# A change to a kernel

A Trainium2 kernel in raw Bass. Each change is traced through the code before it is run; then its result is given, and at the end why.

## The inputs

From the reference program:

~~~python
D_MODEL = 1024
BATCH = 1
SEQ = 512
DEPTH = 1
D_MIX = D_MODEL
N_MIXERS = 4
GROUP_W = D_MIX // N_MIXERS
HEAD_DIM = 64
N_HEADS_G = GROUP_W // HEAD_DIM
SSD_STATE = 128
SSD_CONV = 4
SSD_CHUNK = 128
RWKV_DECAY_LORA = 32
RWKV_A_LORA = 32
RWKV_GATE_LORA = 64
RWKV_GN_EPS = 64e-5
GLA_DK = GROUP_W // 2
GLA_HEAD_K = GLA_DK // N_HEADS_G
GLA_GATE_LORA = 16
GLA_GATE_TAU = 16.0
GLA_CHUNK = 64
MLSTM_CONV = 4
MLSTM_CHUNK = 64
N_EXPERTS = 32
TOP_K = 4
D_EXPERT = D_MODEL
SWIGLU_LIMIT = 7.0
SWIGLU_ALPHA = 1.702
EXPERT_BLOCK = 128
PLE_DIM = 256
DEEPNORM_ALPHA = (2 * DEPTH) ** 0.25
DEEPNORM_BETA = (8 * DEPTH) ** -0.25
LN_EPS = 1e-5
NORM_EPS = 1e-5
SSD_SPLITS = (GROUP_W, GROUP_W, SSD_STATE, SSD_STATE, N_HEADS_G)
RWKV_SPLITS = (GROUP_W, GROUP_W, GROUP_W, RWKV_DECAY_LORA, RWKV_A_LORA, RWKV_GATE_LORA)
GLA_SPLITS = (GLA_DK, GLA_DK, GROUP_W, GLA_GATE_LORA, GROUP_W)
MLSTM_SPLITS = (GROUP_W, GROUP_W, GROUP_W, N_HEADS_G, N_HEADS_G, GROUP_W)
DEPTH_2 = 2
def setup_inputs(seed=0):
    out = dict(first_inputs(seed))
    for name, value in second_inputs(seed + 1).items():
        if name != "x":
            out[name + "_2"] = value
    return out
def setup_inputs(seed=0):
    import zlib
    import numpy as np
    out = dict(_drawn_inputs(seed))
    spreads = {}
    factors = {'mlstm_i_b': 8.0,
     'da_lambda_2': 3.295,
     'da_norm_g_2': 21.443,
     'hg_lb_fwd_2': 8.0,
     'hg_lb_bwd_2': 8.0,
     'hg_norm_g_2': 29.585,
     'conv_b_2': 6.618,
     'mem_2': 3.163,
     'w_mem_kv_2': 3.192}
    for name, (base, spread) in spreads.items():
        noise = np.random.default_rng([zlib.crc32(name.encode()), seed]).standard_normal(out[name].shape)
        drawn = base * np.exp(spread * noise) if base else spread * noise
        out[name] = __import__('jax').numpy.asarray(drawn.astype(out[name].dtype))
    for name, factor in factors.items():
        out[name] = (out[name] * factor).astype(out[name].dtype)
    return out
~~~

## The kernel

This version passes the check below. Parts that the changes do not touch are left out, as marked.

~~~python
from contextlib import ExitStack, contextmanager
import numpy as np
import concourse.bass as bass
from concourse import mybir
F32 = mybir.dt.float32
I32 = mybir.dt.int32
F32R = mybir.dt.float32r
ALU = mybir.AluOpType
ACT = mybir.ActivationFunctionType
AX = mybir.AxisListType
P = 128
S = 512
# ... lines 13 to 138 left out
        sems = [ctx.enter_context(nc.semaphore(n)) for n in names]
# ... lines 140 to 146 left out
        sems = [ctx.enter_context(nc.semaphore(n)) for n in names]
# ... lines 148 to 284 left out
NORM_SEMS = ["x_mean", "x_centred", "x_squared", "x_var", "x_root", "x_inverse", "x_spread", "x_scaled", "x_biased",
             "x_high", "x_low"]
EARLY_SEMS = ["e_summed", "e_shift", "e_prepared", "e_centred", "e_squared"]
# ... lines 288 to 325 left out
        mm = K.nc.tensor.matmul(out[32 * c:32 * c + 32, 0:P], weight, sq[:, c * P:(c + 1) * P], start=False, stop=stop)
    return mm
class Norm:
    def __init__(self, K, x, gain, bias, mu, spare, sq, root, sems, high=None, low=None):
# ... lines 330 to 442 left out
def last_norm(K, x, gain, bias, out):
    nc = K.nc
    with ExitStack() as ctx:
        sq = K.sb(ctx, "sq", [P, DT, S])
        root = K.sb(ctx, "root", [P, P])
        with stage(nc, *NORM_SEMS, "stored") as (block, *sems):
# ... lines 449 to 466 left out
def transposes(K, items):
    nc = K.nc
    with ExitStack() as ctx:
        bank = K.ps(ctx, "bank", [P, 4, NT, P])
        with stage(nc, "turned", "taken_v", "taken_a") as (block, turned, taken_v, taken_a):
            @block.tensor
            def _(pe):
                for n, (src, dst) in enumerate(items):
# ... lines 475 to 480 left out
                    mm.then_inc(turned, 1)
            @block.vector
            def _(dve):
                for n, (src, dst) in enumerate(items):
                    if n % 2 == 0:
                        dve.wait_ge(turned, n + 1)
                        nc.vector.tensor_copy(dst, bank[:, n % 4, 0:src.shape[1] // P, 0:src.shape[0]]).then_inc(taken_v, 1)
            @block.scalar
            def _(act):
                for n, (src, dst) in enumerate(items):
                    if n % 2 == 1:
                        act.wait_ge(turned, n + 1)
# ... lines 493 to 554 left out
def recurrences(K, U, gate_up, g, bonus, y, memory):
    nc = K.nc
    L = [slice(c * P, (c + 1) * P) for c in range(NT)]
# ... lines 558 to 563 left out
    with ExitStack() as ctx:
# ... lines 565 to 594 left out
        names = ["own", "a_own", "picked", "logit", "r_mean", "turned", "v_taken", "a_ready", "g_abs", "g_exp", "g_log", "rows_ready",
# ... lines 596 to 604 left out
        with stage(nc, *names, *MEMORY_SEMS) as (block, *sems):
            memory.signals(sems[len(names):])
            (own, a_own, picked, logit, r_mean, turned, v_taken, a_ready, g_abs, g_exp, g_log, rows_ready,
# ... lines 608 to 630 left out
            def _(pe):
# ... lines 632 to 640 left out
                def turn(n):
# ... lines 642 to 645 left out
                    mm.then_inc(turned, 1)
# ... lines 647 to 831 left out
            def _(act):
                step = Own(act, a_own)
                def turned_part(n):
                    act.wait_ge(turned, n + 1)
# ... lines 836 to 1142 left out
def opening(K, a, x, y, U, lora, gate_up, g, bonus):
    nc = K.nc
    L = [slice(c * P, (c + 1) * P) for c in range(NT)]
# ... lines 1146 to 1150 left out
    with ExitStack() as c1:
# ... lines 1152 to 1178 left out
        py, pz, pzt = ([G[:, 2 * f + i, :].rearrange("p (h t) -> p h t", t=P) for i in range(2)] for f in range(3))
# ... lines 1180 to 1191 left out
        names = ["x_in0", "x_in1", "cols_in", "const_in", "loaded0", "loaded1", "x_high", "x_low", "high_ready", "low_ready", "product",
                 "taken", "own", "a_own", "mixed", "th_ready", "lora_out", "gates", "g_taken", "kk_sq", "kk_sum", "kk_root", "diffs",
                 "exps", "rk", "rk_sum", "bonus_ready", "keys_ready", "turned", "taken_v", "taken_a", "paired", "masked", "ident_in",
                 "level_ready", "y_ready", "y_taken", "z_ready", "x_ready", "pk_made", "pk_masked", "rhs_ready", "rhs_taken", "sa_ready",
                 "sa_taken", "contrib", "started_ready", "chunk_done", "convolved", "active"]
        with stage(nc, *names) as (block, *sems):
            (x_in0, x_in1, cols_in, const_in, loaded0, loaded1, x_high, x_low, high_ready, low_ready, product,
             taken, own, a_own, mixed, th_ready, lora_out, gates, g_taken, kk_sq, kk_sum, kk_root, diffs,
             exps, rk, rk_sum, bonus_ready, keys_ready, turned, taken_v, taken_a, paired, masked, ident_in,
# ... lines 1201 to 1218 left out
            def _(pe):
# ... lines 1220 to 1258 left out
                def turn(n):
# ... lines 1260 to 1269 left out
                    mm.then_inc(turned, 1)
# ... lines 1271 to 1397 left out
            def _(act):
# ... lines 1399 to 1407 left out
                def after(n):
                    act.wait_ge(product, n + 1)
                    if n == U_TILES - 10:
                        act.wait_ge(bonus_ready, 1)
                        act.wait_ge(turned, 2)
# ... lines 1413 to 1426 left out
                def turned_part(n):
                    act.wait_ge(turned, n + 1)
# ... lines 1429 to 1487 left out
            def _(dve):
# ... lines 1489 to 1504 left out
                def turned_part(n):
                    dve.wait_ge(turned, n + 1)
# ... lines 1507 to 1525 left out
                def conv(i, back):
                    u, name, t = CONVS[i]
                    turn = U[:, GOG + i % 2, :]
                    if back == 0:
                        dve.wait_ge(taken, IN_ORDER.index(u) + 1)
                        dve.wait_ge(turned, 2)
# ... lines 1532 to 1670 left out
def arrival(K, a, x, y, gates, kept, saved, gain, bias):
    nc = K.nc
    with ExitStack() as ctx:
# ... lines 1674 to 1704 left out
        names = [f"loaded{r}" for r in range(3)] + ["first_split_h",
            "parts", "parts_taken", "router_in", "b_in", "b_split_h", "b_split_l", "zeroed", "stored", "y_split_h", "y_split_l", "w_split_h", "w_split_l", "product",
            "taken", "own", "logits", "shifted", "exps", "turned", "tokens", "x_in0", "x_in1", "x_summed"]
        with stage(nc, *names, *NORM_SEMS) as (block, *sems):
            loaded = sems[:3]
            (first_split_h, parts, parts_taken, router_in, b_in, b_split_h, b_split_l, zeroed, stored, y_split_h, y_split_l, w_split_h, w_split_l, product,
             taken, own, logits, shifted, exps, turned, tokens, x_in0, x_in1, x_summed) = sems[3:len(names)]
# ... lines 1712 to 1748 left out
            def _(pe):
# ... lines 1750 to 1780 left out
                def turn(k):
# ... lines 1782 to 1785 left out
                    mm.then_inc(turned, 1)
# ... lines 1787 to 1800 left out
            def _(act):
# ... lines 1802 to 1816 left out
                for k in range(DT):
                    act.wait_ge(turned, k + 1)
# ... lines 1819 to 1884 left out
def mixture(K, a, x, gates, kept, saved, gain, shift):
# ... lines 1886 to 1888 left out
    with ExitStack() as ctx:
# ... lines 1890 to 1900 left out
        before = K.sb(ctx, "before", [P, NT - 1, EXPERTS])
# ... lines 1902 to 1930 left out
        with stage(nc, *[f"loaded{r}" for r in range(RAW)], "mask_ready", "placed", "few_ready", "number_ready", "g_high", "copied", "gates_turned",
                   "gates_taken", "late_ready", "late_turned", "late_taken", "spilled", "counted", "cleared", "step_done", "down_in", "over_ready", "bias_in", "w_high", "w_low", "used", "relu", "sigmoid",
                   "h_ready", "own", "turned", "t_high", "t_low", "sel_ready", "slots_ready", "idx_ready", "gathered",
                   "x_turned", "rows_high", "rows_low", "y_ready", "scattered", "trash_ready", "ones_ready", "spared", "issued", "returned", "paid",
                   "down_made", "down_added", *REST_SEMS, *EMBED_SEMS, *NORM_SEMS) as (block, *sems):
            loaded = sems[:RAW]
            n_own = len(sems) - len(REST_SEMS) - len(EMBED_SEMS) - len(NORM_SEMS)
            (mask_ready, placed, few_ready, number_ready, g_high, copied, gates_turned, gates_taken, late_ready, late_turned, late_taken, spilled, counted,
             cleared, step_done, down_in, over_ready, bias_in, w_high, w_low, used, relu, sigmoid, h_ready, own, turned, t_high, t_low, sel_ready, slots_ready,
# ... lines 1940 to 2019 left out
            def _(pe):
# ... lines 2021 to 2033 left out
                def turn(e, c, first):
# ... lines 2035 to 2041 left out
                    mm.then_inc(turned, 1)
# ... lines 2043 to 2113 left out
            def _(act):
# ... lines 2115 to 2130 left out
                def turned_high(e, c):
                    act.wait_ge(turned, e * 2 + (c + 1))
# ... lines 2133 to 2389 left out
class Embedding:
    def __init__(self, K, ctx, sems, a, x, gain, bias, acc, bank, mu, spare):
# ... lines 2392 to 2410 left out
        (self.p_in, self.v_in, self.p_split_h, self.p_split_l, self.v_split_h, self.v_split_l, self.e_made, self.e_taken, self.turned, self.added,
# ... lines 2412 to 2425 left out
    def tensor(self, pe):
# ... lines 2427 to 2440 left out
        def turn(k):
# ... lines 2442 to 2447 left out
            mm.then_inc(self.turned, 1)
# ... lines 2449 to 2515 left out
    def vector(self, dve):
# ... lines 2517 to 2522 left out
        for k in range(DT):
            dve.wait_ge(self.turned, k + 1)
# ... lines 2525 to 2582 left out
def mixers(K, a, layer, x, cs, sn, gain, bias):
# ... lines 2584 to 2586 left out
    with ExitStack() as ctx:
# ... lines 2588 to 2593 left out
        with ExitStack() as c1:
# ... lines 2595 to 2604 left out
                        late["da_parts"] = K.sb(c2, "da_parts", [P, 2, H, S], F32R)
                    if name == "sums":
                        late["ahead_0"] = K.sb(c2, "ahead", [P, 2, D], F32R)
                    if name == "z0":
                        late["ahead_1"] = K.sb(c2, "ahead", [P, 2, D], F32R)
                    if name == "dv":
                        late["positions"] = K.sb(c2, "positions", [P, S], I32)
                quad[name] = K.sb(c1, name, [P, H, S])
            ends = K.sb(c1, "ends", [P, H, NT])
            lb = K.sb(c1, "lb", [P, 3, 2, H])
            eps = K.sb(c1, "eps", [P, 2])
            neglam = K.sb(c1, "neglam", [P, 2])
            pr = K.sb(c1, "pr", [64, 2])
            top = K.sb(c1, "top", [P, 2, 2])
            total = K.sb(c1, "total", [P, 2, 2])
            mtop = K.sb(c1, "mtop", [P, 2, 2])
            mtotal = K.sb(c1, "mtotal", [P, 2, 2])
            acc = K.ps(c1, "acc", [P, 2, 512])
            L = K.ps(c1, "lev", [P, 4, 512])
            X0 = K.mu
            X1 = K.spare
            kk = [quad["hff"], quad["hfb"]]
            q, b, att, vt, hout = quad["hq"], quad["sums"], quad["att"], quad["vt"], quad["hout"]
            z = [quad["z0"], quad["z1"], quad["z2"]]
            dq, dk, dv = quad["dq"], quad["dk"], quad["dv"]
            dvt, hgate, mx, dout = quad["hff"], quad["hfb"], quad["hq"], quad["sums"]
            prob, mem_kv, mout = quad["z0"], quad["vt"], quad["z1"]
            hsq, hsd, dsq = quad["z1"], quad["z2"][:, 0, :], quad["z2"][:, 0:2, :]
            dsd = quad["z2"][:, 2, :].rearrange("p (h t) -> p h t", t=P)
            xsq = [quad["z0"], quad["z1"]]
            dparts = late["da_parts"]
            ahead, given = K.ahead, 0 if K.ahead is None else FIRST_TILES
            queries = quad["hq"][:, :, :].rearrange("p h s -> p (h s)")
            totals = quad["sums"][:, :, :].rearrange("p h s -> p (h s)")
            next_raw = [queries[:, 0:D], queries[:, D:2 * D], totals[:, 0:D]]
            next_high = [late["ahead_0"][:, 1, :], late["ahead_1"][:, 0, :], late["ahead_1"][:, 1, :]]
            pos, angle, turns = late["positions"], dk[:, 0, :], dk[:, 1, :]
            attt = att[:, :, :].rearrange("p h s -> p (h s)")
            pT = attt[:, 0:1024].rearrange("p (a t q) -> p a t q", a=2, q=P)
            mvt = attt[:, 1024:2048].rearrange("p (t c) -> p t c", t=2)
            kv_k = mem_kv[:, 0:2, :].rearrange("p a (h m) -> p (a h) m", m=MEM)
            kv_v = mem_kv[:, 2:4, :].rearrange("p a (h m) -> p (a h) m", m=MEM)
            att4 = att[:, :, :].rearrange("p c (h t) -> p c h t", t=P)
            kt4 = z[0][:, :, :].rearrange("p c (h m) -> p c h m", m=P)
            vt3, dvt3 = vt, dvt
            probs = prob[:, :, :].rearrange("p (a c) s -> p a c s", a=2)
            mprobs = mem_p[:, :].rearrange("p (a m) -> p a m", m=MEM)
            mT = turned_t[:, :].rearrange("p (a t q) -> p a t q", a=2, q=P)
            flat = lambda t: t[:, :, :].rearrange("p h s -> p (h s)")
            destination = ([kk[0][:, t, :] for t in range(4)] + [q[:, t, :] for t in range(4)] + [hout[:, t, :] for t in range(4)]
                           + [kk[1][:, t, :] for t in range(4)] + [dq[:, t, :] for t in range(4)] + [dk[:, t, :] for t in range(4)]
                           + [dv[:, t, :] for t in range(4)] + [mx[:, t, :] for t in range(3)] + [hgate[:, t, :] for t in range(4)] + [mx[:, 3, :]])
            def y_high_tile(t):
                return yh[:, t, :] if t < DT else dparts[:, 0, t - DT, :]
            def y_low_tile(t):
                return yl[:, t, :] if t < DT else dparts[:, 1, t - DT, :]
            def unit_width(n):
                return D if n < NTILE else 6 * P
            def raw_of(n):
                return ahead[n][0] if n < given else raw[:, n % 3, 0:unit_width(n)]
            def high_of(n):
                return ahead[n][1] if n < given else wh[:, n % 3, 0:unit_width(n)]
            def bank_of(n):
                return L[:, 3, :] if n == 2 else acc[:, n % 2 if n < 30 else 0, :]
            def order(d):
                return list(range(NT - 1, -1, -1)) if d else list(range(NT))
            def half_of(i):
                return 4 << (i - 1)
            def query_side(ap, i, d):
                return ap.rearrange("p g (n two m) -> p g n two m", two=2, m=half_of(i))[:, :, :, 0 if d else 1, :]
            def masked(mask, i, d, wide):
                m = mask.bitcast(I32).rearrange("p (n two m) -> p n two m", two=2, m=half_of(i))[:, :, 0 if d else 1, :]
                return m.unsqueeze(1).to_broadcast([P, wide, 64 // half_of(i), half_of(i)])
            def blocks(t, m):
                return t[:, :, :].rearrange("p h (n m) -> p (h n) m", m=m)
            names = ["loaded0", "loaded1", "loaded2", "mem_in", "high_ready", "low_ready", "product", "taken", "lam_prod", "lam_sum",
                     "lam_exp", "own", "lb_diff", "lb_ready", "gate_in", "clamped", "logs", "k_ready", "q_ready", "offset", "decay",
                     "decayed", "matched", "kept", "v_turned", "v_taken", "k_turned", "k_taken", "contrib", "state_ready",
                     "chunk_done", "put_f", "put_b", "cleared", "rot_done", "rot_used", "roped", "dv_turned", "dv_taken",
                     "h_squared", "h_mean", "h_root", "h_inverse", "h_spread", "d_inverse", "d_spread", "g_ready", "h_normed", "h_gated", "a_scored", "a_max", "a_exps", "a_mixed", "a_turned",
                     "a_gathered", "a_summed", "a_stored", "m_scored", "m_max", "m_exps", "m_mixed", "m_turned", "m_gathered",
                     "m_summed", "m_stored", "d_squared", "d_mean", "d_root", "d_normed",
                     "mv_turned", "mv_taken", "yh_ready", "yl_ready", "eps_ready", "w_taken", "positions_in",
                     "turned", "rope_ready"] + EARLY_SEMS + NORM_SEMS
            with stage(nc, *names) as (block, *sems):
                (loaded0, loaded1, loaded2, mem_in, high_ready, low_ready, product, taken, lam_prod, lam_sum,
                 lam_exp, own, lb_diff, lb_ready, gate_in, clamped, logs, k_ready, q_ready, offset, decay,
                 decayed, matched, kept, v_turned, v_taken, k_turned, k_taken, contrib, state_ready,
                 chunk_done, put_f, put_b, cleared, rot_done, rot_used, roped, dv_turned, dv_taken,
                 h_squared, h_mean, h_root, h_inverse, h_spread, d_inverse, d_spread, g_ready, h_normed, h_gated, a_scored, a_max, a_exps, a_mixed, a_turned,
                 a_gathered, a_summed, a_stored, m_scored, m_max, m_exps, m_mixed, m_turned, m_gathered,
                 m_summed, m_stored, d_squared, d_mean, d_root, d_normed,
                 mv_turned, mv_taken, yh_ready, yl_ready, eps_ready, w_taken, positions_in,
                 turned, rope_ready), norm_sems = sems[:-len(NORM_SEMS) - len(EARLY_SEMS)], sems[-len(NORM_SEMS):]
                early = Early(K, x, 6, K.mu[:, :], K.spare[:, :], lambda j: kk[j // 4][:, j % 4, :], sems[-len(NORM_SEMS) - len(EARLY_SEMS):-len(NORM_SEMS)])
                norm = Norm(K, x, gain, bias, X0[:, :], X1[:, :], lambda j: xsq[j // 4][:, j % 4, :], turned_t[:, 0:P],
                            norm_sems, high, low)
                x_low = norm.low_ready
                loaded = [loaded0, loaded1, loaded2]
                steps = [(h, j) for h in range(H) for j in range(NT)]
                @block.sync
                def _(sp):
                    if given:
                        sp.dma_start(raw[:, 0, :], a["w_in_2"][layer][TILE_AT[3]]).then_inc(loaded[0], 16)
                        sp.dma_start(raw[:, 1, :], a["w_in_2"][layer][TILE_AT[4]]).then_inc(loaded[1], 16)
                        sp.dma_start(raw[:, 2, :], a["w_in_2"][layer][TILE_AT[5]]).then_inc(loaded[2], 16)
                    for n in range(2 * given, NTILE + len(OUT_UNITS)):
                        if n >= 3:
                            sp.wait_ge(low_ready, n - 2)
                        if n >= NTILE:
                            t, f = OUT_UNITS[n - NTILE]
                            src = a["w_out_2"][layer][t][:, f * 6 * P:(f + 1) * 6 * P]
                        else:
                            src = a["w_in_2"][layer][TILE_AT[n]]
                        sp.dma_start(raw[:, n % 3, 0:unit_width(n)], src).then_inc(loaded[n % 3], 16)
                        if n == 1 and layer == 0:
                            sp.dma_start(pos[:, :], a["positions_2"].to_broadcast([P, S])).then_inc(positions_in, 16)
                        if n == T_MX + 3:
                            sp.wait_ge(chunk_done, 8)
                            sp.dma_start(mem_kv[:, :, :].rearrange("p h (a m) -> p (h a) m", m=MEM), a["mem_kv"][layer]).then_inc(mem_in, 16)
                    for u in range(FIRST_TILES):
                        n = NTILE + len(OUT_UNITS) + u
                        sp.wait_ge(low_ready, n - 2)
                        sp.dma_start(next_raw[u], a["w_up_2"][layer][u // 2][:, u % 2 * D:(u % 2 + 1) * D]).then_inc(loaded[n % 3], 16)
                @block.gpsimd
                def _(pool):
                    if given:
                        pool.wait_ge(low_ready, given)
                    nc.gpsimd.memset(att[:, :, :], 0.0).then_inc(cleared, 1)
                    pool.wait_ge(chunk_done, 4)
                    nc.gpsimd.memset(att[:, :, :], 0.0).then_inc(cleared, 1)
                @block.tensor
                def _(pe):
                    def room_for(n):
                        if n >= 31:
                            pe.wait_ge(taken, n)
                        elif n >= 2:
                            pe.wait_ge(taken, n - 1)
                    def tile(n, half=None):
                        o = bank_of(n)
                        ks = range(DT) if half is None else range(4 * half, 4 * half + 4)
                        if not half:
                            pe.wait_ge(high_ready, n + 1 - given)
                            room_for(n)
                        for k in ks:
                            c = slice(k * P, (k + 1) * P)
                            nc.tensor.matmul(o, wh[:, n % 3, c], high[:, k, :], start=(k == 0), stop=False)
                            nc.tensor.matmul(o, wh[:, n % 3, c], low[:, k, :], start=False, stop=False)
                        if not half:
                            pe.wait_ge(low_ready, n + 1)
                        for k in ks:
                            c = slice(k * P, (k + 1) * P)
                            mm = nc.tensor.matmul(o, wl[:, n % 2, c], high[:, k, :], start=False, stop=(k == DT - 1))
                        if half != 0:
                            mm.then_inc(product, 1)
                    def first_tiles():
                        for k in range(DT):
                            c = slice(k * P, (k + 1) * P)
                            pe.wait_ge(norm.high_ready, k + 1)
                            for n in range(FIRST_TILES):
                                if k == 0 and n >= given:
                                    pe.wait_ge(high_ready, n + 1)
                                nc.tensor.matmul(bank_of(n), high_of(n)[:, c], high[:, k, :], start=(k == 0), stop=False)
                            pe.wait_ge(x_low, k + 1)
                            for n in range(FIRST_TILES):
                                nc.tensor.matmul(bank_of(n), high_of(n)[:, c], low[:, k, :], start=False, stop=False)
                        for n in range(FIRST_TILES):
                            pe.wait_ge(low_ready, n + 1)
                            for k in range(DT):
                                c = slice(k * P, (k + 1) * P)
                                mm = nc.tensor.matmul(bank_of(n), wl[:, n % 2, c], high[:, k, :], start=False, stop=(k == DT - 1))
                            mm.then_inc(product, 1)
                    def lam():
                        pe.wait_ge(lam_prod, 1)
                        nc.tensor.matmul(X1[:, 0:2], K.c("ones", 64), pr[:, :], start=True, stop=True).then_inc(lam_sum, 1)
                    def turn_values(t):
                        pe.wait_ge(taken, T_I + t + 1)
                        if t:
                            pe.wait_ge(v_taken, t)
                        for c in range(NT):
                            mm = nc.tensor.transpose(X0[:, c * P:(c + 1) * P], hout[:, t, c * P:(c + 1) * P], K.c("ident"))
                        mm.then_inc(v_turned, 1)
                    def round0(d):
                        pe.wait_ge(decayed, 14 * d + 2)
                        if d:
# ... lines 2790 to 2798 stand in the diff
                        zq = query_side(zz[:, :, :], i, d)
                        n64 = 64 // half_of(i)
                        pe.wait_ge(decayed, 14 * d + 2 + 2 * i)
                        pe.wait_ge(kept, 14 * d + (4 if i < 3 else 2 * i))
                        for j in (0, 1):
                            for cc in (0, 1):
# ... lines 2805 to 2812 stand in the diff
                            pe.wait_ge(decayed, 14 * d + 13)
                            pe.wait_ge(kept, 14 * d + 12)
                        bank = (L[:, 0, :], L[:, 1, :], X0[:, :], L[:, 0, :])[h]
                        if h == 2 and d == 0:
                            pe.wait_ge(v_taken, 4)
                        if h == 3:
                            pe.wait_ge(k_taken, 4 * d + 1)
                        for c in range(NT):
                            mm = nc.tensor.transpose(bank[:, c * P:(c + 1) * P], z[2][:, h, c * P:(c + 1) * P], K.c("ident"))
                        mm.then_inc(k_turned, 1)
                    def contributions(d):
                        pe.wait_ge(k_taken, 4 * d + 4)
                        for i in range(3):
                            c = order(d)[i]
                            bank = (L[:, 0, :], L[:, 1, :], X0[:, :])[i]
                            for h in range(H):
                                mm = nc.tensor.matmul(bank[:, h * P:(h + 1) * P], kt4[:, c, h, :], vt3[:, c, h * P:(h + 1) * P],
                                                      start=True, stop=True)
                            mm.then_inc(contrib, 1)
                    def chunk(d, i):
                        c = order(d)[i]
                        s = slice(c * P, (c + 1) * P)
                        if i == 0:
                            pe.wait_ge(kept, 14 * d + 14)
                            pe.wait_ge(decayed, 14 * d + 14)
                        else:
                            pe.wait_ge(state_ready, 3 * d + i)
                        for h in range(H):
                            o = L[:, (2, 3, 0, 1)[i], h * P:(h + 1) * P]
                            if i:
                                r = (i - 1) * P
                                nc.tensor.matmul(o, kk[d][:, h, r:r + P], z[1][:, h, s], start=True, stop=False)
                            mm = nc.tensor.matmul(o, vt3[:, c, h * P:(h + 1) * P], att4[:, c, h, :], start=(i == 0), stop=True)
                        mm.then_inc(chunk_done, 1)
                    def rot(i):
                        pe.wait_ge(taken, T_DQ + i + 1)
                        pe.wait_ge(rot_used, i) if i else pe.wait_ge(lam_exp, 1)
                        src = dq if i < 4 else dk
                        nc.tensor.matmul(X1[:, :], K.c("rot"), src[:, i % 4, :], start=True, stop=True).then_inc(rot_done, 1)
                    def turn_dv(t):
                        pe.wait_ge(taken, T_DV + t + 1)
                        if t == 0:
                            pe.wait_ge(rot_used, 8)
                        if t == 1:
                            pe.wait_ge(state_ready, 6)
                        if t >= 2:
                            pe.wait_ge(dv_taken, t - 1)
                        for c in range(NT):
                            mm = nc.tensor.transpose((X1, X0)[t % 2][:, c * P:(c + 1) * P], dv[:, t, c * P:(c + 1) * P], K.c("ident"))
                        mm.then_inc(dv_turned, 1)
                    def token_means(bank, squares, at):
                        for c in range(NT):
                            mm = nc.tensor.matmul(bank[32 * c:32 * c + 32, at * P:(at + 1) * P], K.c("mean128", P, 0, 32), squares[:, c * P:(c + 1) * P],
                                                  start=True, stop=True)
                        return mm
                    def token_spread(bank, root):
                        for c in range(NT):
                            row = K.c("ident")[:, 32 * c:32 * c + 1].to_broadcast([P, P])
                            mm = nc.tensor.matmul(bank[:, c * P:(c + 1) * P], row, root, start=True, stop=True)
                        return mm
                    def h_means():
                        pe.wait_ge(h_squared, 1)
                        for h in range(H):
                            mm = token_means(L[:, 0, :], hsq[:, h, :], h)
                        mm.then_inc(h_mean, 1)
                    def h_spreads():
                        pe.wait_ge(h_inverse, 1)
                        for h in range(H):
                            token_spread(L[:, h, :], hsd[:, h * P:(h + 1) * P]).then_inc(h_spread, 1)
                    def scores(n):
                        h, j = steps[n]
                        if n == 0:
                            pe.wait_ge(roped, 8)
                        if n < 2:
                            pe.wait_ge(h_normed, 2 * n + 2)
                        if n >= 2:
                            pe.wait_ge(a_exps, 2 * (n - 1))
                        for c in (0, 1):
                            r = slice(64 * c, 64 * c + 64)
                            mm = nc.tensor.matmul(L[:, 2 * (n % 2) + c, :], dq[r, h, j * P:(j + 1) * P], dk[r, h, :], start=True, stop=True)
# ... lines 2893 to 3082 left out
                def _(act):
# ... lines 3084 to 3111 left out
                    def far(d, i):
                        zz = z[(i + 1) % 3]
                        act.wait_ge(offset, 13 * d + 1 + 2 * i)
                        nc.scalar.activation(zz[:, :, :], zz[:, :, :], ACT.Exp).then_inc(decay, 1)
# ... lines 3116 to 3197 left out
                    if layer == 0:
                        act.wait_ge(turned, 1)
                        nc.scalar.activation(sn[:, :], angle, ACT.Sin).then_inc(rope_ready, 1)
                        nc.scalar.activation(cs[:, :], turns, ACT.Sin).then_inc(rope_ready, 1)
# ... lines 3202 to 3330 left out
                def _(dve):
# ... lines 3332 to 3350 left out
                    def rope_quarter():
                        step(nc.vector.scalar_tensor_tensor(turns, angle, -1.0, angle, ALU.mult, ALU.max))
                        nc.vector.tensor_scalar(turns, turns, -1.0, float(np.pi / 2), ALU.mult, ALU.add).then_inc(turned, 1)
# ... lines 3354 to 3381 left out
                    def far(d, i):
                        half = half_of(i)
                        bb, zz = blocks(b, 2 * half), blocks(z[(i + 1) % 3], 2 * half)
# ... lines 3385 to 3391 left out
                        nc.vector.tensor_tensor(zz[:, :, qs], bb[:, :, qs], wide, ALU.subtract).then_inc(offset, 1)
                        nc.vector.tensor_tensor(zz[:, :, ks], wide, bb[:, :, ks], ALU.subtract).then_inc(offset, 1)
# ... lines 3394 to 3399 left out
                    def weigh(d, i):
                        half = half_of(i)
                        zz, qq, kb = blocks(z[(i + 1) % 3], 2 * half), blocks(q, 2 * half), blocks(kk[d], 2 * half)
                        qs, ks = (slice(0, half), slice(half, 2 * half)) if d else (slice(half, 2 * half), slice(0, half))
                        dve.wait_ge(decay, 10 * d + 2 + i)
                        nc.vector.tensor_tensor(zz[:, :, qs], qq[:, :, qs], zz[:, :, qs], ALU.mult).then_inc(decayed, 1)
                        nc.vector.tensor_tensor(zz[:, :, ks], kb[:, :, ks], zz[:, :, ks], ALU.mult).then_inc(decayed, 1)
# ... lines 3407 to 3452 left out
                        nc.vector.tensor_tensor(o, o, L[:, (2, 3, 0, 1)[i], :].rearrange("p (h m) -> p h m", m=P), ALU.add).then_inc(put_b, 1)
                    def rope(i):
                        o = (dq if i < 4 else dk)[:, i % 4, :]
                        if i == 0 and layer == 0:
                            dve.wait_ge(rope_ready, 2)
                        dve.wait_ge(rot_done, i + 1)
                        nc.vector.tensor_tensor(turned_t[:, :], X1[:, :], sn[:, :], ALU.mult).then_inc(rot_used, 1)
                        step(nc.vector.tensor_tensor(o, o, cs[:, :], ALU.mult))
                        dve.wait_ge(rot_used, i + 1)
                        nc.vector.tensor_tensor(o, o, turned_t[:, :], ALU.add).then_inc(roped, 1)
                        dve.wait_ge(roped, i + 1)
                    def maxima(n):
                        dve.wait_ge(a_scored, n + 1)
                        if n >= 2:
                            dve.wait_ge(a_exps, 2 * (n - 1))
                        step(nc.vector.tensor_reduce(top[:, n % 2, 0:2], L[:, 2 * (n % 2):2 * (n % 2) + 2, :], AX.X, ALU.max, negate=True))
                        nc.vector.tensor_scalar(top[:, n % 2, 0:2], top[:, n % 2, 0:2], 0.125, None, ALU.mult).then_inc(a_max, 1)
                    def mix(n):
                        dve.wait_ge(a_exps, 2 * (n + 1))
                        step(nc.vector.reciprocal(total[:, n % 2, 0:2], total[:, n % 2, 0:2]))
                        p0, p1 = probs[:, n % 2, 0, :], probs[:, n % 2, 1, :]
                        step.go(nc.vector.tensor_scalar(total[:, n % 2, 1:2], total[:, n % 2, 1:2], neglam[:, 0:1], None, ALU.mult))
                        step(nc.vector.tensor_scalar(p0, p0, total[:, n % 2, 0:1], None, ALU.mult))
                        nc.vector.scalar_tensor_tensor(p0, p1, total[:, n % 2, 1:2], p0, ALU.mult, ALU.add).then_inc(a_mixed, 1)
                    def mem_maxima(n):
                        dve.wait_ge(m_scored, n + 1)
                        if n >= 2:
                            dve.wait_ge(m_exps, n - 1)
                        step(nc.vector.tensor_reduce(mtop[:, n % 2, 0:1], acc[:, 1, 0:MEM], AX.X, ALU.max, negate=True))
                        nc.vector.tensor_scalar(mtop[:, n % 2, 0:1], mtop[:, n % 2, 0:1], P ** -0.5, None, ALU.mult).then_inc(m_max, 1)
                    def mem_mix(n):
                        dve.wait_ge(m_exps, n + 1)
                        step(nc.vector.reciprocal(mtotal[:, n % 2, 0:1], mtotal[:, n % 2, 0:1]))
                        nc.vector.tensor_scalar(mprobs[:, n % 2, :], mprobs[:, n % 2, :], mtotal[:, n % 2, 0:1], None, ALU.mult).then_inc(m_mixed, 1)
                    def h_norm(h):
                        dve.wait_ge(h_spread, h + 1)
                        nc.vector.scalar_tensor_tensor(hout[:, h, :], hout[:, h, :], K.col("hg_norm_g_2", layer), L[:, h, :], ALU.mult, ALU.mult).then_inc(h_normed, 1)
                    def h_gate(h):
                        dve.wait_ge(g_ready, 1)
                        dve.wait_ge(h_normed, h + 1)
                        nc.vector.tensor_tensor(hout[:, h, :], hout[:, h, :], hgate[:, h, :], ALU.mult).then_inc(h_gated, 1)
                    def d_recip(i):
                        dve.wait_ge(d_root, i + 1)
                        r = dsd[:, (0, 2, 3)[i]:(2, 3, 4)[i], :]
                        nc.vector.reciprocal(r, r).then_inc(d_inverse, 1)
                    def d_norm(h):
                        dve.wait_ge(d_spread, h + 1)
                        spread = acc[:, 0, :] if h < 3 else X1[:, :]
                        nc.vector.scalar_tensor_tensor(dout[:, h, :], dout[:, h, :], K.col("da_norm_g_2", layer), spread, ALU.mult, ALU.mult).then_inc(d_normed, 1)
                    def y_low(src, t, n):
                        dve.wait_ge(yh_ready, n + 1)
                        nc.vector.tensor_tensor(y_low_tile(t), src, y_high_tile(t), ALU.subtract).then_inc(yl_ready, 1)
                    def out_take(t):
                        dve.wait_ge(product, NTILE + OUT_UNITS.index((t, 1)) + 1)
                        dve.wait_ge(norm.biased, t + 1)
                        nc.vector.scalar_tensor_tensor(x[:, t, :], x[:, t, :], ALPHA2, L[:, t % 4, :], ALU.mult, ALU.add).then_inc(w_taken, 1)
                    lf = K.col("da_lambda_2", 4 * layer, 64, 4).rearrange("p (a b) -> p a b", b=2)
                    nc.vector.tensor_tensor(pr[:, :], lf[:, :, 0], lf[:, :, 1], ALU.mult).then_inc(lam_prod, 1)
                    for i, name in enumerate(("hg_lb_fwd_2", "hg_lb_bwd_2")):
                        nc.vector.tensor_tensor(lb[:, 0, i, :], K.col(name, H, P, H), K.col(name, 0, P, H), ALU.subtract).then_inc(lb_diff, 1)
                    nc.vector.memset(eps[:, 0:1], 1e-6).then_inc(eps_ready, 1)
                    nc.vector.memset(eps[:, 1:2], 1e-6 / share ** 2).then_inc(eps_ready, 1)
                    if layer:
                        norm.dve_early(dve)
                    else:
                        norm.dve(dve, mean_made=True)
                    low_part(0)
                    low_part(1)
                    if layer == 0:
                        rope_angle()
                    low_part(2)
                    dve.wait_ge(lb_ready, 1)
                    step(nc.vector.tensor_scalar(lb[:, 1, :, :], lb[:, 0, :, :], -1.0, 1.0, ALU.mult, ALU.add))
                    if layer == 0:
                        rope_turns()
                    low_part(3)
                    if layer == 0:
                        rope_rest()
                    low_part(4)
                    if layer == 0:
                        rope_quarter()
                    low_part(5)
                    clamp(0)
                    dve.wait_ge(lam_exp, 1)
                    step(nc.vector.tensor_tensor(neglam[:, 0:1], neglam[:, 1:2], neglam[:, 0:1], ALU.subtract))
                    step(nc.vector.tensor_scalar(neglam[:, 0:1], neglam[:, 0:1], lam_init, None, ALU.subtract))
                    low_part(6)
                    accumulate(0)
                    near(0)
                    low_part(7)
                    far(0, 1)
                    low_part(8)
                    low_part(9)
                    weigh0(0)
                    low_part(10)
                    weigh(0, 1)
                    keep0(0)
                    far(0, 2)
                    low_part(11)
                    far(0, 3)
                    weigh(0, 2)
                    keep(0, 1)
                    low_part(12)
                    far(0, 4)
                    weigh(0, 3)
                    keep(0, 2)
                    low_part(13)
                    far(0, 5)
                    weigh(0, 4)
                    keep(0, 3)
                    low_part(14)
                    weigh(0, 5)
                    keep(0, 4)
                    to_end(0)
                    low_part(15)
                    weigh_ends(0)
                    low_part(16)
                    keep(0, 5)
                    clamp(1)
                    low_part(17)
                    state(0, 0)
                    state(0, 1)
                    state(0, 2)
                    accumulate(1)
                    low_part(18)
                    near(1)
                    low_part(19)
                    far(1, 1)
                    low_part(20)
                    weigh0(1)
                    weigh(1, 1)
                    low_part(21)
                    keep0(1)
                    far(1, 2)
                    rope(0)
                    low_part(22)
                    far(1, 3)
                    weigh(1, 2)
                    keep(1, 1)
                    rope(1)
                    low_part(23)
                    far(1, 4)
                    weigh(1, 3)
                    keep(1, 2)
                    rope(2)
                    low_part(24)
                    far(1, 5)
                    weigh(1, 4)
                    keep(1, 3)
                    rope(3)
                    low_part(25)
                    weigh(1, 5)
                    low_part(26)
                    keep(1, 4)
                    to_end(1)
                    rope(4)
                    weigh_ends(1)
                    rope(5)
                    low_part(27)
                    keep(1, 5)
                    rope(6)
                    low_part(28)
                    state(1, 0)
                    state(1, 1)
                    state(1, 2)
                    rope(7)
# ... lines 3619 to 3687 left out
def feed_forward(K, a, layer, x, gain, bias):
# ... lines 3689 to 3694 left out
    with ExitStack() as ctx:
# ... lines 3696 to 3711 left out
        with stage(nc, "loaded0", "loaded1", "loaded2", "high_ready", "low_ready", "product", "centre", "sides", "silu", "full", "done",
                   "done_low", "taken", *EARLY_SEMS, *NORM_SEMS) as (block, *sems):
            loaded = sems[:3]
            high_ready, low_ready, product, centre, sides, silu, full, done, done_low, taken = sems[3:13]
            norm = Norm(K, x, gain, bias, K.mu[:, :], K.spare[:, :], None, cv[:, 0, 0:P], sems[13 + len(EARLY_SEMS):], high, low)
            early = Early(K, x, 7, K.mu[:, :], K.spare[:, :], lambda j: sq[:, j, :], sems[13:13 + len(EARLY_SEMS)])
# ... lines 3718 to 3968 left out
~~~

## The check

Each version is built for the chip and then run in the instruction-level simulator with its race detector on. The run must end, and the outputs must be finite and agree with the reference within bounds. A version can fail by a data race, a semaphore race, a deadlock, NaN or inf, wrong values, a read of memory that it has not written, or a refusal by the build. The simulator fills memory that was never written with NaN and refuses most reads of bytes that still belong to an earlier tile.

## Change 1, to the kernel above

~~~diff
--- before.py
+++ after.py
@@ -2790,9 +2790,10 @@
                             pe.wait_ge(state_ready, 3)
                             pe.wait_ge(put_f, 4)
                         for c in range(NT):
-                            s = slice(c * P, (c + 1) * P)
                             for h in range(H):
-                                mm = nc.tensor.matmul(L[:, c, h * P:(h + 1) * P], z[1][:, h, s], z[0][:, h, s], start=True, stop=True)
+                                for r in (0, 64):
+                                    s, g = slice(c * P + r, c * P + r + 64), h * P + r
+                                    mm = nc.tensor.matmul(L[r:r + 64, c, g:g + 64], z[1][:, h, s], z[0][:, h, s], start=True, stop=True)
                             mm.then_inc(matched, 1)
                     def level(d, i):
                         zz = z[(i + 1) % 3]
@@ -2805,8 +2806,16 @@
                                 c = 2 * j + cc
                                 for h in range(H):
                                     g = (cc * H + h) * 64
-                                    mm = nc.tensor.matmul(L[:, 2 * (i % 2) + j, g:g + 64], zz[:, h, c * P:(c + 1) * P],
-                                                          zq[:, h, c * n64:(c + 1) * n64, :], start=True, stop=True)
+                                    if i == 5:
+                                        r = 64 * d
+                                        mm = nc.tensor.matmul(L[r:r + 64, 2 * (i % 2) + j, g:g + 64], zz[:, h, c * P + r:c * P + r + 64],
+                                                              zq[:, h, c:c + 1, :], start=True, stop=True)
+                                        continue
+                                    for side in (0, 1):
+                                        r, b0 = 64 * side, c * n64 + side * n64 // 2
+                                        mm = nc.tensor.matmul(L[r:r + 64, 2 * (i % 2) + j, g + 32 * side:g + 32 * side + 32],
+                                                              zz[:, h, c * P + r:c * P + r + 64], zq[:, h, b0:b0 + n64 // 2, :],
+                                                              start=True, stop=True)
                             mm.then_inc(matched, 1)
                     def turn_keys(d, h):
                         if h == 0:
~~~

### Trace

1. The hunks.
 - Hunk 1 (`round0`): the 128×128 product into `L[:, c, h * P:(h + 1) * P]` becomes two 64×64 products into `L[r:r + 64, c, g:g + 64]`, r in (0, 64). It touches all four banks of `L` and the operands `z[1]` and `z[0]`. The increment of `matched` stays once per c.
 - Hunk 2 (`level`): for i = 5, one 64-row product at rows `r = 64 * d`. For i < 5, two products with 64 rows and 32 columns each. It touches banks `2 * (i % 2) + j` of `L`. `matched` stays once per j.
 - No line of the vector engine, no wait and no allocation is altered.

2. Are the new shapes legal? In `round0` with c = 0, h = 0, r = 64: the stationary operand is `z[1][:, 0, 64:128]`, which is [128, 64]. The moving operand is `z[0][:, 0, 64:128]`, also [128, 64]. The output is `L[64:128, 0, 64:128]`, which is [64, 64]. With c = 3, h = 3, r = 64: s = 448:512 and g = 448, so the output ends at column 512, inside one bank. The output starts at partition 0 or 64. The Trainium skill's TensorE page puts the column tile at the output's start partition, one of 0, 32, 64 or 96. All 128 contraction rows are used, so there is only one row tile, and the PSUM collision between different row tiles cannot arise. Legal.

3. Does each product use the right pairs? `half_of(i)` gives 4, 8, 16, 32, 64 for i = 1..5.
 - i = 1: n64 = 16, and blocks of 8 positions. For c = 0, side 1: r = 64 and b0 = 0 + 16 // 2 = 8. The blocks 8:16 hold positions 64..127, matching keys 64:128. The moving size is 8·4 = 32, into columns g + 32..g + 64.
 - i = 4: n64 = 2. For c = 3, side 1: b0 = 6 + 1 = 7, one block of 64 at positions 448..511. Its query half has 32 columns, and the keys are 3·128 + 64 = 448:512. Consistent.
 - i = 5: n64 = 1. For d = 0, `query_side` takes index 1 and keys are rows 0:64, so r = 0. For d = 1 the queries are index 0 and the keys the second half, so r = 64. That matches `ks` in `weigh`. The moving operand `zq[:, h, c:c + 1, :]` has 64 elements.
 Every in-block pair therefore still lands at its old row and column: the old column of block n was n·half, and side 1 starts at 32.

4. Do the semaphores still count the same? In `round0`, `mm.then_inc(matched, 1)` stands after the h loop, four per direction. In `level` it stands after the cc loop, two per call. With i = 5 the `continue` comes after `mm` is set. The skill's TensorE page has matmuls completing in program order, so the last one covers the added ones before it. The waits on `decayed` and `kept` before the writes are unchanged, and the new writes are a subset of the old bytes. No new race or deadlock.

5. Do `start=True` flags in one bank damage neighbours? Each product is a complete group (`start=True, stop=True`). By the skill's PSUM page, the start clears bits and not data. Nothing later accumulates without a start onto these bytes: `chunk` opens its i = 0 groups with `start=(i == 0)` and the others with the `kk` product. Harmless.

6. What is no longer written? After `round0`, in every 128-column group, rows 0..63 of columns 64..127 and rows 64..127 of columns 0..63 are left alone. After `level` with i < 5, rows 0..63 of columns g + 32..g + 63 and rows 64..127 of columns g..g + 31 are left. With i = 5 a whole 64-row half is left. The question is whether a reader still takes those bytes.

7. The bodies of `keep0` and `keep` are left out. The helper `masked` is printed: it returns `m.unsqueeze(1).to_broadcast([P, wide, 64 // half_of(i), half_of(i)])`. That is 128 partitions and 64 columns per group, so the operand paired with it must also span 128 partitions and all 64 columns. The diff does not alter it. The helper splits neither rows 0:64 from 64:128 nor columns 0:32 from 32:64, so `keep(0, 1)` reads the unwritten quarters.

8. Did anything else write those bytes first? Take d = 0, i = 1, j = 0: bank 2·1 + 0 = 2. For cc = 0, h = 1, g = 64. The bytes left out are rows 0..63, columns 96..127. `round0` with c = 2, h = 0 wrote rows 0..63 only at columns 0..63, and rows 64..127 at columns 64..127. So `round0` did not fill them. Among the printed writers before that point, `bank_of` sends only n = 2 to `L[:, 3, :]` and the other tiles to `acc`; `lam` writes `X1`; `turn_values` writes `X0`. `chunk` fills bank 2 only after all levels of d = 0. `turn_keys` writes banks 0 and 1, also after them. No printed line writes rows 0..63, columns 96..127 of bank 2 under `L` before `keep(0, 1)`. The same holds for rows 0..63, columns 64..127 of bank 0 at `keep0(0)`, if that reads all rows. Before the change, `round0` filled all four banks completely, which is what made later full-width reads safe.

9. Does the mask make it harmless? `mask.bitcast(I32)` and the clears `nc.gpsimd.memset(att[:, :, :], 0.0)` point to a predicated copy onto zeros. Then a masked-out NaN or old value would not be stored, and the results would be right on values alone. For d = 1 the case is milder: the four `chunk` calls of d = 0 wrote every bank in full. But the check also judges the read itself. `L` is allocated in `mixers` by `K.ps(c1, "lev", [P, 4, 512])`, and earlier stages take PSUM tensors of their own. In d = 0 the skipped bytes are therefore either never written or left from an earlier tensor. A predicate does not shrink the access pattern. If instead the mask were a factor, its zeros would not drop a NaN.

10. Weighing. Pairs, shapes, banks and counts come out right. The fault is on the reading side: the vector engine's full 128-partition read of `L` in the first direction covers quarters that no printed line fills. It does not depend on the schedule, and it is first met at `keep0(0)` or `keep(0, 1)`. The expected failure is a refused read of stale or unwritten PSUM. The doubt is whether a masked-out element counts as read, since the body of `keep` is not printed; if it does not count, the version passes.

Verdict before the run: it reads memory that it has not written, or goes out of bounds (chance of passing: 40 in 100).

### Result

The version read memory that it had not written, or went out of bounds.

~~~text
RuntimeError: Attempt to read data for psum tensor lev_189 (id: 16) accessed memory that's potentially conflicting with
  - pu_122 (line 172, 
~~~

## Trying a fix

Steps 8 and 10 hold: `lev_189` (id 16) is the tensor of `L`, and skipped bytes in the refused read still belong to the earlier `pu_122`, whose entry is cut after line 172. Banks 0 to 2 need one full write before `round0(0)`; tile 2 already fills bank 3.

~~~diff
--- before.py
+++ after.py
@@ -3522,4 +3522,5 @@
                     nc.vector.memset(eps[:, 0:1], 1e-6).then_inc(eps_ready, 1)
                     nc.vector.memset(eps[:, 1:2], 1e-6 / share ** 2).then_inc(eps_ready, 1)
+                    step(nc.vector.memset(L[:, 0:3, :], 0.0))
                     if layer:
                         norm.dve_early(dve)
~~~

The memset gives every byte of banks 0 to 2 a finite value in each `mixers` call. `step` waits for it, and the later increments of `decayed` hold `round0(0)` behind it, so no matmul there races it. Every smaller product stays. The risk is a left-out line that uses those banks earlier or counts `own` absolutely; both look unlikely. Masked-out values were finite products before too, so the outputs should hold. Chance of passing: 85 in 100.

The patched version passed the check.

The run confirms that with banks 0 to 2 written under `L`, no refused read, race or wrong value remains; it was not run on a chip. The patch cures the fault, keeping every narrowed product and adding one memset and its wait on the vector engine. "need one full write before `round0(0)`" is too strict: only the skipped bytes that are read need a write, before their first read, and the old `round0` was itself that write. The wait in `step`, the order through `decayed` and the finite old values rest on left-out lines.

## Why change 1 failed

The deciding rule is the check's own: most reads of bytes that still belong to an earlier tile are refused. Before the change, `L[:, c, h * P:(h + 1) * P]` in `round0` wrote all 128 rows of every bank, so each later full-width read was safe.

The I32 mask and the zeroed `att` suggest a predicated copy that drops the skipped elements, so a chip would likely be unharmed; not run. In that case the memset changes no value that is kept and serves the check alone.

The trace in hindsight. The forecast was right. Steps 6 to 8 decided it: the skipped quarters, the unchanged full-width read, and no earlier writer of those bytes under `L`.

Step 9 is false in "In d = 0 the skipped bytes are therefore either never written or left from an earlier tensor". Bank 3 was filled by tile n = 2, and `round0` had filled part of what `level` skips: in bank 2, for g = 0, rows 0..63 of columns 32..63. The statement holds only for those skipped bytes of banks 0 to 2 that no earlier write under `L` had filled.

Step 7's "reads the unwritten quarters" was inferred from `masked`, since the keep bodies are left out, and the message as printed names neither the reader nor the bank. If the reader is a keep that selects by the mask, the result settles step 10's doubt: masked-out elements count as read. Neither the failing run nor the patched version shows whether the mask selects or multiplies.

To carry over. When the writes to a tensor are narrowed, for instance to skip masked-out blocks, check whether the reader's access pattern narrowed too; if not, find who writes each skipped byte under that tensor before its first read, in PSUM bank by bank.
